# A change to a kernel

A Trainium2 kernel in raw Bass. Each change is traced through the code before it is run; then its result is given, and at the end why.

## The inputs

From the reference program:

~~~python
D_MODEL = 1024
BATCH = 1
SEQ = 2048
DEPTH = 1
DEC_BATCH = 1
DEC_SEQ = 32
PAST_LEN = 2048
CHUNK = 64
POOL_WINDOWS = (2, 4, 8, 16)
N_POOL_GROUPS = 4
POOL_GROUP_DIM = 128
POOL_WIDTH = N_POOL_GROUPS * POOL_GROUP_DIM
POOL_OUT_GROUP = D_MODEL // N_POOL_GROUPS
POOL_BUF = max(POOL_WINDOWS) - 1
N_HEADS = 8
N_KV_HEADS = 2
HEAD_DIM = 64
Q_GROUP = N_HEADS // N_KV_HEADS
ATTN_WIDTH = N_HEADS * HEAD_DIM
KV_WIDTH = N_KV_HEADS * HEAD_DIM
WINDOW = 128
WINDOW_CHUNKS = WINDOW // CHUNK
ROPE_DIM = HEAD_DIM // 4
ROPE_THETA = 500000.0
D_FF = 4 * D_MODEL
RMS_EPS = 1e-6
IN_WIDTH = POOL_WIDTH + ATTN_WIDTH + 2 * KV_WIDTH + 2 * D_MODEL
kernel_name = "hybrid_pool_swa_sink_streaming_step"
_drawn_inputs = setup_inputs
def setup_inputs(seed: int = 0) -> dict:
    key = jax.random.key(seed)
    ks = jax.random.split(key, 20)
    f32 = jnp.float32
    kv_buf = min(WINDOW, PAST_LEN)
    n = lambda k, s, sc: jax.random.normal(k, s, f32) * sc
    return {
        "x_prompt": n(ks[0], (BATCH, SEQ, D_MODEL), 1.0),
        "x_sample": n(ks[1], (DEC_BATCH, DEC_SEQ, D_MODEL), 1.0),
        "cache_k": n(ks[2], (DEPTH, DEC_BATCH, kv_buf, N_KV_HEADS, HEAD_DIM), 1.0),
        "cache_v": n(ks[3], (DEPTH, DEC_BATCH, kv_buf, N_KV_HEADS, HEAD_DIM), 1.0),
        "state_pool": n(ks[4], (DEPTH, DEC_BATCH, POOL_BUF, POOL_WIDTH), 1.0),
        "norm_mix": 1.0 + n(ks[5], (DEPTH, D_MODEL), 0.02),
        "w_in": n(ks[6], (DEPTH, D_MODEL, IN_WIDTH), D_MODEL ** -0.5),
        "sinks": n(ks[7], (DEPTH, N_HEADS), 0.5),
        "w_pool": n(ks[8], (DEPTH, N_POOL_GROUPS, POOL_GROUP_DIM, POOL_OUT_GROUP), POOL_GROUP_DIM ** -0.5),
        "pool_scale": 1.0 + n(ks[9], (DEPTH, D_MODEL), 0.02),
        "w_attn_up": n(ks[10], (DEPTH, ATTN_WIDTH, D_MODEL), ATTN_WIDTH ** -0.5),
        "w_out": n(ks[11], (DEPTH, D_MODEL, D_MODEL), D_MODEL ** -0.5),
        "norm_mlp": 1.0 + n(ks[12], (DEPTH, D_MODEL), 0.02),
        "w_up": n(ks[13], (DEPTH, D_MODEL, D_FF), D_MODEL ** -0.5),
        "w_down": n(ks[14], (DEPTH, D_FF, D_MODEL), D_FF ** -0.5),
        "norm_final": 1.0 + n(ks[15], (D_MODEL,), 0.02),
    }
def setup_inputs(seed=0):
    import zlib
    import numpy as np
    out = dict(_drawn_inputs(seed))
    spreads = {}
    factors = {'sinks': 8.0, 'pool_scale': 6.159, 'norm_mlp': 3.367, 'norm_final': 2.844}
    for name, (base, spread) in spreads.items():
        noise = np.random.default_rng([zlib.crc32(name.encode()), seed]).standard_normal(out[name].shape)
        drawn = base * np.exp(spread * noise) if base else spread * noise
        out[name] = __import__('jax').numpy.asarray(drawn.astype(out[name].dtype))
    for name, factor in factors.items():
        out[name] = (out[name] * factor).astype(out[name].dtype)
    return out
~~~

## The kernel

This version passes the check below. Parts that the changes do not touch are left out, as marked.

~~~python
from contextlib import ExitStack
import numpy as np
import concourse.bass as bass
from concourse import mybir
F32 = mybir.dt.float32
F32R = mybir.dt.float32r
ALU = mybir.AluOpType
ACT = mybir.ActivationFunctionType
AX = mybir.AxisListType.X
P = 128
D = 1024
KD = D // P
SEQ, DEC = 2048, 32
TB = 512
NB = SEQ // TB
CH = 64
NC = TB // CH
NT = TB // P
HD = 64
NJ = 4
# ... lines 21 to 25 left out
DFF = 4096
NQ = DFF // D
WIDTH = P * KD
CMAX = TB + DEC
# ... lines 30 to 32 left out
EPS = 1e-6
SCALE = HD ** -0.5
# ... lines 35 to 42 stand in the diff
UNITS = M_MLP + 2 * KD * NQ
AO_WIDTH = (NJ + 1) * P
RAW = 4
K_HALF = TB // 2 + CH
ROT = HD // 4
PARTNERS = [(p + ROT // 2) % ROT if p < ROT else p for p in range(32)]
# ... lines 49 to 55 stand in the diff
PHASES = 2 * NQ
ORDER = [(0, 1), (0, 5), (1, 1), (1, 5), (0, 2), (1, 2), (0, 6), (0, 3), (1, 6), (1, 3), (0, 7), (1, 7), (2, 5), (0, 4),
         (2, 2), (1, 4), (2, 1), (3, 5), (3, 1), (3, 2), (2, 6), (2, 3), (3, 6), (3, 3), (2, 7), (3, 7), (2, 4), (3, 4)]
NT7 = len(ORDER)
TOKENS = PHASES * NT7
RING = 8
QUAD = {1: 0, 5: 1, 3: 2, 7: 3, 6: 4, 2: 5, 4: 6}
SUM = {5: 0, 6: 1, 7: 2, 3: 3}
SPLIT_PHASES = (0, 2, 4, 6, 7)
WIN = [("qkv", 0), ("qkv", 2), ("qkv", 4), ("xp", 0), ("xp", 2)] + [("gp", m) for m in (0, 2, 4, 6)] + [
    ("ga", m) for m in (0, 2, 4, 6)]
NPAIR = len(WIN)
GATES = NPAIR - 4
# ... lines 69 to 75 left out
        at = 7 * (GATES + m // 2) + 9.2 + 2 * (m % 2)
# ... lines 77 to 81 left out
MTOK = [tok for _, tok in mixer_tokens()]
NM = len(MTOK)
TT = NM + TOKENS
def place_of(key):
    return next(i for i, at in enumerate(KEYS) if at >= key)
ATT_AT = [place_of(31 + 4 * n) for n in range(NC + 2)]
# ... lines 88 to 103 stand in the diff
          y0, y123, k_new, v_new, p_new, k_old_out, v_old_out, ks_new, vs_new, ps_new):
    with ExitStack() as ctx:
        def sem(name):
            return ctx.enter_context(nc.semaphore(name))
        class Signal:
            def __init__(self, name, items):
                self.sem = sem(name)
                self.count = {item: n + 1 for n, item in enumerate(items)}
        def cols(b):
            return CMAX if b == 0 else TB
# ... lines 114 to 120 left out
        def place(name, shape, at, dt=F32):
# ... lines 122 to 126 left out
        hT = own("hT", [P, KD, CMAX])
# ... lines 128 to 130 left out
        rms, acc = own("rms", [P, CMAX]), own("acc", [P, CMAX])
# ... lines 132 to 158 left out
        wring = place("wring", [P, RING, 2, QW], at_w, F32R)
# ... lines 160 to 164 left out
        work = place("work", [P, 5, CMAX], at_z)
# ... lines 166 to 178 left out
        def mix_set(p):
            return x_set if p % 2 else mid_set if p < GATES else att_set
        n_split = len(SPLIT_PHASES) * PAIRS
        sums_d = nc.dram_tensor("weight_sums", [PHASES * PAIRS, P, 4, QW], F32, kind="Internal").ap()
        split_d = nc.dram_tensor("weight_split", [n_split, P, 3, 2, QW], F32, kind="Internal").ap()
        mix_sums_d = nc.dram_tensor("mix_sums", [NPAIR, P, QW], F32, kind="Internal").ap()
        mix_split_d = nc.dram_tensor("mix_split", [NPAIR, P, 3, 2, QW], F32, kind="Internal").ap()
# ... lines 186 to 192 left out
        g_mix, p_scale, g_mlp, g_fin = (vec[:, i * KD:(i + 1) * KD] for i in range(4))
        eps = eps_tile[:, :]
        smax, negm, sinkd, esink, rsum, den, rden = (columns[:, i, :] for i in range(7))
        prod = [ctx.enter_context(nc.psum_tensor(f"prod{i}", [P, 2, 512], F32)) for i in range(2)]
        auxA = ctx.enter_context(nc.psum_tensor("auxA", [P, 2, 512], F32))
        auxB = ctx.enter_context(nc.psum_tensor("auxB", [P, 2, 512], F32))
        def pview(t, b):
            return t[:, 0:2, 0:CMAX // 2] if b == 0 else t[:, 0:1, 0:TB]
        def sview(ap, b):
            return ap[:, 0:cols(b)].rearrange("p (s n) -> p s n", s=2 if b == 0 else 1)
        def f(ap):
            return ap.bitcast(F32)
# ... lines 205 to 243 left out
        ring_in = [sem(f"ring_in{i}") for i in range(RING)]
        set_out = [sem(f"set_out{i}") for i in range(2)]
        mix_out = [sem(f"mix_out{i}") for i in range(2)]
# ... lines 247 to 250 left out
        down_added = sem("down_added")
# ... lines 252 to 257 left out
        def tile_at(kind, b, k):
            if kind == "x" or (kind, b) == ("h", 0):
                return k
            return ORD[k] if kind == "h" or b == 0 else FK[k]
        s_sq = Signal("squared", [(*n, k) for n in norms for k in range(KD)])
# ... lines 263 to 270 left out
        s_fg = Signal("final_gained", [(b, tile_at("f", b, k)) for b in blocks[:-1] for k in range(KD)])
# ... lines 272 to 295 left out
        s_gz = Signal("gate_scaled", [(0, kind, m) for kind in ("gp", "ga") for m in range(KD)])
# ... lines 297 to 299 left out
        s_ga = Signal("attn_gate", tiles)
        s_gat = Signal("attn_gated", tiles)
        s_mrg = Signal("merged", tiles)
        s_mH = Signal("merged_high", tiles)
        s_mL = Signal("merged_low", tiles)
        s_h = Signal("h_added", [(b, m) for b in blocks for m in (range(KD) if b == 0 else ORD)])
        pairs = [(p,) for p in range(PHASES * PAIRS)]
        split_pairs = [(p,) for (p,) in pairs if p // PAIRS in SPLIT_PHASES]
        s_S = Signal("weights_summed", pairs)
# ... lines 309 to 315 stand in the diff
        gain_pairs = [(*n, j) for n in gained for j in range(PAIRS)]
        s_xr = Signal("x_normed", [(b, m) for b in later for m in ORD])
        s_g = Signal("gained", [(*n, m) for n in gained for m in ORD])
# ... lines 319 to 335 left out
        s_add = Signal("down_product_added", [(b, q, j, r) for b in later for q in range(NQ) for j, r in ORDER if r != 2])
        def wait(eng, signal, *item):
            eng.wait_ge(signal.sem, signal.count[item])
# ... lines 339 to 342 left out
        raw_at, raw_count, raw_free = {}, {}, {}
        at, landed, holder = 0, [0] * (2 * RAW), {}
        for item in splits:
            width = 1 if item[0] == "tok" else 2
            slot = at % (2 * RAW)
# ... lines 348 to 354 left out
        for b in later:
            for i in range(TT):
                if presplit(i):
                    landed[((b - 1) * TT + i) % RING] += 16
                    ring_count[b, i] = landed[((b - 1) * TT + i) % RING]
        set_count, landed = {}, [0, 0]
        for p in range(PHASES * PAIRS):
# ... lines 362 to 368 stand in the diff
                found += [(b + 1, i) for i in range(max(lo - TT, 0), hi - TT) if not presplit(i)]
# ... lines 370 to 372 left out
        def ring_slot(b, i):
            return ((b - 1) * TT + i) % RING
        def wait_split_low(eng, *item):
            eng.wait_ge(w_low, split_no[item])
        def wait_raw(eng, *item):
            eng.wait_ge(raw_in[raw_at[item]], raw_count[item])
# ... lines 379 to 388 left out
        def wait_place(eng, b, i):
            eng.wait_ge(prod_done, UNITS + (b - 1) * TT + i + 1)
        def wait_token(eng, b, t):
            wait_place(eng, b, NM + t)
        def hid(q, i):
            return 8 * q + i + 1
        def inverse(kind, b):
            return acc if kind == "f" or (kind == "x" and b > 0) else rms
        def squares_bank(kind, b):
            return (kind == "h" and b > 0) or (kind == "x" and b > 1) or (kind == "f" and b > 0)
        def squares(kind, b, k):
            if (kind, b) == ("x", 0):
                return hT[:, k, :]
# ... lines 402 to 407 stand in the diff
            def raw_place_free(*item):
                for before in raw_free[item]:
                    wait_split_low(sp, *before)
                    if before[0] == "plain":
                        wait(sp, s_S, before[2] // 2)
                    if before[0] == "mix" and MIXER[before[2]][0] in ("qkv", "xp", "gp", "ga"):
                        wait(sp, s_MS, WIN.index((MIXER[before[2]][0], MIXER[before[2]][1] // 2 * 2)))
            def load_mixer_unit(i):
                raw_place_free("mix", 0, i)
                w, slot = unit_width(i), raw_at["mix", 0, i]
                sp.dma_start(raw[:, slot // 2, 0:w], weights[i, :, 0:w]).then_inc(raw_in[slot], 16)
            def load_plain_unit(n):
                raw_place_free("plain", 0, n)
                slot = raw_at["plain", 0, n]
                sp.dma_start(raw[:, slot // 2, :], weights[plain_row(n), :, :]).then_inc(raw_in[slot], 16)
            def quarter(row, half):
                return weights[row, :, half * QW:(half + 1) * QW]
            def raw_source(i):
                if i >= NM:
                    ph, k = divmod(i - NM, NT7)
                    j, r = ORDER[k]
                    if r in (1, 2, 4):
                        return quarter(mlp_row(ph // 2, ph % 2, j + PAIRS if r == 4 else j), r != 1)
                    return sums_d[ph * PAIRS + j, :, SUM[r], :]
# ... lines 432 to 438 stand in the diff
                return weights[row, :, NJ * P:AO_WIDTH] if tok[0] == "pool" else weights[row, :, 0:NJ * P]
            def load_raw_token(b, i):
                raw_place_free("tok", b, i)
# ... lines 442 to 456 stand in the diff
                sp.dma_start(xT[:, k, :], x0[:, k, :]).then_inc(x_first[k], 16)
            load_mixer_unit(1)
            sp.dma_start(cst[:, :], consts).then_inc(const_in, 16)
            load_mixer_unit(2)
            sp.dma_start(rope_0[:, :, 0:TB], tables[:, :, 0:TB]).then_inc(rope_in, 16)
            sp.dma_start(rope_0[:, :, TB:CMAX], tables[:, :, SEQ:SEQ + DEC]).then_inc(rope_in, 16)
# ... lines 463 to 479 left out
            for b in later:
                for i in range(-RING if b == 1 else 0, TT):
                    if (b, i) == (1, -RING):
                        for p in (NPAIR - 2, NPAIR - 1):
                            sp.wait_ge(mix_out[p % 2], mix_count(p))
                    if (b, i) == (1, 4 - RING):
                        sp.wait_ge(set_out[0], set_count[PHASES * PAIRS - 2])
                    for at in raw_tokens(b, ahead - (b - 1) * TT, i + 14):
                        load_raw_token(*at)
# ... lines 489 to 504 stand in the diff
                    t = i - NM
                    if b + 1 < NB and 0 <= t < NT7 and t % 3 == 2 and t // 3 < KD:
                        k = t // 3
                        if k == 0:
                            wait(sp, s_h, b, KD - 1)
                        sp.dma_start(xT[:, k, 0:TB], x123[b, :, k, :]).then_inc(x_in, 16)
            sp.wait_ge(copy_out, 32)
        @block.tensor
        def _(pe):
# ... lines 514 to 711 left out
            def mixer(b):
                for i, tok in enumerate(MTOK):
# ... lines 714 to 717 left out
                    if tok[0] == "att":
# ... lines 719 to 725 stand in the diff
                    if i in ATT_AT:
                        attention(b, ATT_AT.index(i))
            def plain_up(q):
                for i in range(KD):
                    if i >= 2:
                        pe.wait_ge(relu_done, hid(q, i - 2))
# ... lines 732 to 742 left out
            def plain_down(q):
                for i in range(KD):
                    if i >= 2:
                        pe.wait_ge(down_added, hid(q, i - 2))
                    else:
                        pe.wait_ge(relu_done, hid(q, KD - 2 + i))
                    wait_split_low(pe, "plain", 0, 16 * q + KD + i)
                    wslot = wm[:, i % 2]
                    for n, k in enumerate(ORD):
                        if i == 0:
# ... lines 753 to 759 stand in the diff
                j, r = ORDER[k]
                i = NM + ph * NT7 + k
# ... lines 762 to 834 left out
        def _(act):
            def copy(out, in_, scale=1.0):
                return nc.scalar.activation(out, in_, ACT.Copy, scale=scale)
            def split_high(i):
                wait_raw(act, "mix", 0, i)
                w = unit_width(i)
                copy(wm[:, i % 2, 0, 0:w], raw[:, raw_at["mix", 0, i] // 2, 0:w]).then_inc(w_high, 1)
            def split_high_plain(n):
                wait_raw(act, "plain", 0, n)
                copy(wm[:, n % 2, 0, :], raw[:, raw_at["plain", 0, n] // 2, :]).then_inc(w_high, 1)
            def split_high_token(b, i):
# ... lines 846 to 854 stand in the diff
                    if k == 0:
                        wait(act, s_sum, *norms[at - 1])
                        if kind == "f" and b + 1 < NB:
                            wait(act, s_xr, b + 1, ORD[KD - 1])
                    if k >= 2:
                        wait(act, s_acc, kind, b, k - 1)
                elif at and k >= 2:
                    wait(act, s_acc, kind, b, max(1, k - 2))
                elif at:
                    wait(act, s_acc, *norms[at - 1], KD - 1)
                nc.scalar.activation(sview(squares(kind, b, k), b if kind != "x" or b == 0 else 1),
                                     sview(src[:, tile_at(kind, b, k), :], b if kind != "x" or b == 0 else 1),
                                     ACT.Square).then_inc(s_sq.sem, 1)
# ... lines 868 to 871 left out
            def gained_high(kind, b, k):
                src, gain = (xT, g_mix) if kind == "x" else (hT, g_mlp)
# ... lines 874 to 924 left out
            def merged_high(b, m):
                if (b, m) == (0, 0):
                    act.wait_ge(mix_out[0], mix_count(GATES - 1))
                if b > 0 and m == 0:
                    wait(act, s_pL, b, G - 1)
                wait(act, s_mrg, b, m)
                copy(midH[:, m, 0:cols(b)], hT[:, m, 0:cols(b)], 0.5).then_inc(s_mH.sem, 1)
# ... lines 932 to 943 left out
            def gain(kind, b, m):
                j = m % PAIRS
                src, by = (xT, g_mix) if kind == "x" else (hT, g_mlp)
                if kind == "x":
                    wait(act, s_xr, b, m)
                    if b > 1 and m in (0, 1):
                        wait(act, s_L2, b - 1, NQ - 1, m + 2)
                elif m == 0:
                    wait(act, s_gat, b, KD - 1)
                    wait(act, s_pL, b, G - 1)
                if m < PAIRS and j >= 2:
                    wait(act, s_gL5, kind, b, j - 2)
                to = z(j, 0, 2) if m < PAIRS else z(j, 3, 7, 3)
                copy(to, halves(src[:, m, 0:TB]), by[:, m:m + 1]).then_inc(s_g.sem, 1)
            def gain_high(kind, b, m):
                j = m % PAIRS
                if m < PAIRS:
                    wait(act, T1_of[kind], kind, b, j)
                    copy(n7H[:, 0:2, j, :], z(j, 1, 3)).then_inc(s_gH2.sem, 1)
                else:
                    wait(act, T4_of[kind], kind, b, j)
                    copy(n7H[:, 2:7, j, :], z(j, 3, 8)).then_inc(s_gH5.sem, 1)
            def mix_sums_high(p):
                s_, high, _ = mix_set(p)
                wait(act, s_MS, p)
                if p >= 2:
# ... lines 970 to 976 stand in the diff
                wait(act, s_MH, p)
                act.dma_start(mix_split_d[p, :, :, 0, :], f(high[:, :, :])).then_inc(mix_out[p % 2], 16)
                wait(act, s_ML, p)
                act.dma_start(mix_split_d[p, :, :, 1, :], f(low[:, :, :])).then_inc(mix_out[p % 2], 16)
            def step_0(i):
# ... lines 982 to 989 left out
                if kind == "qkv" and m <= NJ:
                    if m == NJ:
                        wait(act, s_q, 0, 0)
                    copy(sview(work[:, Q_TILE[m % NJ], :], 0), pview(prod[i % 2], 0)).then_inc(s_tmp.sem, 1)
                if kind == "gp":
                    wait(act, s_gz, 0, "gp", m)
                    gate = hT[:, m, :]
                    nc.scalar.activation(gate, gate, ACT.Tanh, scale=0.5).then_inc(s_gp.sem, 1)
                if kind == "ga":
                    wait(act, s_gz, 0, "ga", m)
                    gate = work[:, m % 2, :]
                    nc.scalar.activation(gate, gate, ACT.Tanh, scale=0.5).then_inc(s_ga.sem, 1)
                if kind == "ao":
                    merged_high(0, m)
                if kind == "out":
                    wait(act, s_h, 0, m)
                    gained_high("h", 0, m)
                    square("h", 0, m, hT)
                if i == 6:
                    copy_v(0)
# ... lines 1010 to 1019 stand in the diff
                    store_carry(0)
            def tanh(out, in_):
                return nc.scalar.activation(out, in_, ACT.Tanh, scale=0.5)
            def win_step(b, p, r):
                kind, m = WIN[p]
                first, second = mix_tiles(p)
# ... lines 1026 to 1049 left out
            def win_gate(b, p, r):
                kind, m = WIN[p]
                if kind in ("gp", "ga"):
                    done = s_gp if kind == "gp" else s_ga
                    first, second = mix_tiles(p)
# ... lines 1055 to 1060 left out
            def mixer_step(b, i):
# ... lines 1062 to 1069 left out
                if tok[0] == "out" and tok[2]:
                    m = ORD[tok[1]]
                    wait(act, s_h, b, m)
# ... lines 1073 to 1079 stand in the diff
                if i == TRANSPOSE_AT:
                    copy_v(b)
                    if b == NB - 1:
# ... lines 1083 to 1089 left out
            def sums_high(p):
                st, split = p % 2, p // PAIRS in SPLIT_PHASES
                s_, high, _ = mlp_sets[st]
# ... lines 1093 to 1135 left out
            def plain_down(q):
                for i in range(KD):
# ... lines 1138 to 1157 stand in the diff
                    wait(act, s_L2, b, q, j - 2)
                elif q > 0:
# ... lines 1160 to 1162 left out
                copy(z(j, 1, 2), bank_a(j).unsqueeze(1)).then_inc(s_z1.sem, 1)
# ... lines 1164 to 1184 left out
            def up_step(b, q, k):
# ... lines 1186 to 1237 left out
                if k == 27:
                    square_z3(b, q, 2)
                    high5(b, q, 3)
                    high2(b, q, 2)
# ... lines 1242 to 1253 stand in the diff
                    if k == 2:
                        act.wait_ge(x_in, 16 + 128 * b)
                    square("x", b + 1, k // 3, xT)
                if q < NQ - 1:
                    return
                if b + 1 < NB:
# ... lines 1260 to 1269 stand in the diff
            for k in range(KD):
# ... lines 1271 to 1276 left out
            for b in blocks:
                if b == 0:
# ... lines 1279 to 1282 left out
                    for q in range(NQ):
# ... lines 1284 to 1289 stand in the diff
                for i in range(NM):
                    wait_place(act, b, i)
                    mixer_step(b, i)
                for q in range(NQ):
                    for k in range(NT7):
                        wait_token(act, b, 2 * q * NT7 + k)
# ... lines 1296 to 1307 left out
        def _(dve):
# ... lines 1309 to 1323 left out
            def split_low_token(b, i):
                dve.wait_ge(w_high, split_no["tok", b, i])
                slot, w = wring[:, ring_slot(b, i)], token_width(i)
# ... lines 1327 to 1330 left out
            def add_square(kind, b, k):
                wait(dve, s_sq, kind, b, k)
                n = cols(b)
                if k == 1:
                    if (kind, b) == ("f", 0):
                        wait(dve, s_xr, 1, ORD[KD - 1])
                    tt(acc[:, 0:n], squares(kind, b, 0)[:, 0:n], squares(kind, b, 1)[:, 0:n], ALU.add).then_inc(s_acc.sem, 1)
                elif k > 1:
                    wait(dve, s_acc, kind, b, k - 1)
                    tt(acc[:, 0:n], acc[:, 0:n], squares(kind, b, k)[:, 0:n], ALU.add).then_inc(s_acc.sem, 1)
            def invert(kind, b):
                r = inverse(kind, b)[:, 0:cols(b)]
# ... lines 1343 to 1349 stand in the diff
                    ins.then_inc(s_r.sem, 1)
            def gained_low(kind, b, k):
                src, gain = (xT, g_mix) if kind == "x" else (hT, g_mlp)
# ... lines 1353 to 1425 left out
            def xp_out(m):
                src, to = pview(prod[m % 2], 0), xb_0[:, m, :]
                tt(to[:, 16:16 + 272], src[:, 0, :], rms[:, 0:272], ALU.mult)
                tt(to[:, 16 + 272:XW], src[:, 1, 0:240], rms[:, 272:TB], ALU.mult)
                tt(to[:, XWMAX - DEC:XWMAX], src[:, 1, 240:272], rms[:, TB:CMAX], ALU.mult).then_inc(s_xb.sem, 1)
            def scale_gate(m, to):
                tt(sview(to, 0), pview(prod[m % 2], 0), sview(rms, 0), ALU.mult).then_inc(s_gz.sem, 1)
            def gate_pool(b, m):
                if b == 0:
                    wait(dve, s_pp, b, m)
                wait(dve, s_gp, b, m)
                h = sview(hT[:, m, :], b)
                up = pview(auxA if m % 2 else auxB, 0) if b == 0 else auxB[:, m % 2:m % 2 + 1, :]
                stt(out=h, in0=h, scalar=1.0, in1=up, op0=ALU.add, op1=ALU.mult).then_inc(s_pool.sem, 1)
            def merge(b, m):
                n = cols(b)
                wait(dve, s_ga, b, m)
                t = work[:, m % 2, :] if b == 0 else gate_tile(m)
                up = pview(prod[m % 2], 0) if b == 0 else auxA[:, m % 2:m % 2 + 1, :]
                stt(out=sview(t, b), in0=sview(t, b), scalar=1.0, in1=up, op0=ALU.add, op1=ALU.mult).then_inc(s_gat.sem, 1)
                wait(dve, s_gat, b, m)
                wait(dve, s_pool, b, m)
                stt(out=hT[:, m, 0:n], in0=hT[:, m, 0:n], scalar=p_scale[:, m:m + 1], in1=t[:, 0:n],
                    op0=ALU.mult, op1=ALU.add).then_inc(s_mrg.sem, 1)
            def merged_low(b, m):
                n = cols(b)
                wait(dve, s_mH, b, m)
                stt(out=midL[:, m, 0:n], in0=hT[:, m, 0:n], scalar=0.5, in1=f(midH[:, m, 0:n]),
                    op0=ALU.mult, op1=ALU.subtract).then_inc(s_mL.sem, 1)
# ... lines 1455 to 1460 left out
            def gain_first(kind, b, j):
                wait(dve, s_g, kind, b, j)
                tt(z(j, 2, 3), z(j, 1, 2), z(j, 0, 1), ALU.subtract).then_inc(T1_of[kind].sem, 1)
            def gain_rest(kind, b, j):
                wait(dve, s_g, kind, b, j + PAIRS)
                tt(z(j, 4, 5), z(j, 3, 4), z(j, 0, 1), ALU.subtract).then_inc(T3_of[kind].sem, 1)
                gain_second(kind, b, j)
                wait(dve, s_gT2, kind, b, j)
                tt(z(j, 7, 8), z(j, 6, 7), z(j, 5, 6), ALU.add).then_inc(T4_of[kind].sem, 1)
# ... lines 1470 to 1473 left out
            def gain_first_low(kind, b, j):
                wait(dve, T1_of[kind], kind, b, j)
                wait(dve, s_gH2, kind, b, j)
                low(n7L[:, 0:2, j, :], z(j, 1, 3), n7H[:, 0:2, j, :]).then_inc(s_gL2.sem, 1)
            def gain_rest_low(kind, b, j):
                wait(dve, T4_of[kind], kind, b, j)
                wait(dve, s_gH5, kind, b, j)
                low(n7L[:, 2:7, j, :], z(j, 3, 8), n7H[:, 2:7, j, :]).then_inc(s_gL5.sem, 1)
            def mix_sums_low(p):
                s_, high, low_ = mix_set(p)
                wait(dve, s_MH, p)
                low(low_[:, :, :], s_[:, 0:3, :], high[:, :, :]).then_inc(s_ML.sem, 1)
            def step_0(i):
# ... lines 1487 to 1490 left out
                if i == NJ + 1:
                    v = work[:, 1, :]
                    wait(dve, s_q, 0, 1)
                    tt(sview(v, 0), pview(prod[i % 2], 0), sview(rms, 0), ALU.mult).then_inc(s_vn.sem, 1)
                if kind == "xp":
                    xp_out(m)
                if kind == "gp":
                    scale_gate(m, hT[:, m, :])
                if kind == "ga":
                    scale_gate(m, work[:, m % 2, :])
                if kind == "ao":
                    merge(0, m)
                if kind == "out":
                    if m == 0:
                        dve.wait_ge(x_again, 16)
                    tt(sview(hT[:, m, :], 0), sview(xT[:, m, :], 0), pview(prod[i % 2], 0), ALU.add).then_inc(s_h.sem, 1)
# ... lines 1507 to 1512 left out
                    split_low_plain(i + 2 - M_MLP)
                if kind == "out":
                    gained_low("h", 0, m)
                    add_square("h", 0, m)
                if kind == "ao":
                    merged_low(0, m)
                if i == 0:
                    invert("x", 0)
                if i == 1:
                    scale_angles()
                if i in ROTATE_0:
# ... lines 1524 to 1531 stand in the diff
                    wait(dve, s_m1, b, p)
                    wait(dve, s_m0, b, p)
                    tt(first, first, prod[p % 2][:, 1, :], ALU.add).then_inc(s_m01.sem, 1)
# ... lines 1535 to 1537 left out
            def mixer_step(b, i):
# ... lines 1539 to 1557 left out
                if tok[0] == "out" and tok[2]:
# ... lines 1559 to 1564 left out
                    else:
                        gain_rest("h", b, j)
                        add_square("h", b, tok[1])
# ... lines 1568 to 1575 stand in the diff
                    norm_probs(b, ATT_AT.index(i))
            def sums_low(n):
                p = n // 2
                if n % 2 == 0 and p // PAIRS in SPLIT_PHASES:
                    wait(dve, s_SH, p)
                    s_, high, low_ = mlp_sets[p % 2]
# ... lines 1582 to 1606 left out
            def plain_down(q):
                for i in range(KD):
                    m, n = ORD[i], 16 * q + KD + i
# ... lines 1610 to 1628 stand in the diff
                tt(z(j, 0, 2), z(j, 0, 2), banks_cb(j), ALU.add).then_inc(s_t1.sem, 1)
            def relu_z01(b, q, j):
                wait(dve, s_t1, b, q, j)
                stt(out=z(j, 0, 2), in0=z(j, 0, 2), scalar=0.0, in1=halves(rms[:, 0:TB]), op0=ALU.max,
                    op1=ALU.mult).then_inc(s_y01.sem, 1)
# ... lines 1634 to 1739 left out
            def down_step(b, q, k):
# ... lines 1741 to 1746 left out
                if q == 1 and b + 1 < NB and k in (8, 12, 16, 20):
                    invert_part("x", b + 1, k // 4 - 2)
                if q < NQ - 1:
# ... lines 1750 to 1764 stand in the diff
                gained_low("x", 0, k)
# ... lines 1766 to 1795 left out
        def _(pool):
# ... lines 1797 to 1801 left out
            def sums(s_, first, second, signal):
                a11, a12 = raw[:, first, 0:QW], raw[:, first, QW:2 * QW]
                a21, a22 = raw[:, second, 0:QW], raw[:, second, QW:2 * QW]
                link(tt(s_[:, 2, :], a11, a21, ALU.subtract))
                link(tt(s_[:, 1, :], s_[:, 2, :], a22, ALU.subtract))
                tt(s_[:, 0, :], s_[:, 1, :], a11, ALU.subtract)
                tt(s_[:, 3, :], a12, s_[:, 1, :], ALU.add).then_inc(signal.sem, 1)
            def sum_weights(p):
                wait_raw(pool, "plain", 0, 2 * p)
                wait_raw(pool, "plain", 0, 2 * p + 1)
                if p >= 2:
# ... lines 1813 to 1821 stand in the diff
                    wait(pool, s_nL, "x", 0, KD - 1)
# ... lines 1823 to 1829 stand in the diff
                if b == 0:
# ... lines 1831 to 1911 left out
    for at in range(0, P, half):
# ... lines 1913 to 1920 left out
    def cols(at):
        return np.arange(at, at + P)
# ... lines 1923 to 1932 left out
        "ga": lambda m: tile(w_in, cols(ga0 + m * P)),
        "ao": lambda m: tile(up_rows, cols(m * P)),
# ... lines 1935 to 1938 left out
    for kind, m in MIXER:
# ... lines 1940 to 1983 left out
    first = token_major(got["y0"])
# ... lines 1985 to 1992 left out
~~~

## The check

Each version is built for the chip and then run in the instruction-level simulator with its race detector on. The run must end, and the outputs must be finite and agree with the reference within bounds. A version can fail by a data race, a semaphore race, a deadlock, NaN or inf, wrong values, a read of memory that it has not written, or a refusal by the build. The simulator fills memory that was never written with NaN and refuses most reads of bytes that still belong to an earlier tile.

## Change 1, to the kernel above

~~~diff
--- before.py
+++ after.py
@@ -35,8 +35,8 @@
 MASKED = -1e30
 ORD = [0, 4, 1, 5, 2, 6, 3, 7]
 MIXER = [("qkv", m) for m in range(6)] + [("xp", m) for m in range(G)] + [("gp", m) for m in range(KD)]
-for m in range(0, KD, 2):
-    MIXER += [("ga", m), ("ga", m + 1), ("ao", m), ("ao", m + 1)]
+for m in range(KD):
+    MIXER += [("ga", m), ("ao", m)]
 MIXER += [("out", m) for m in range(KD)]
 M_MLP = len(MIXER)
 M_OUT = M_MLP - KD
@@ -49,7 +49,7 @@
 POOLED = KD - G
 ATT0 = 8
 Q_TILE = (0, 1, 3, 4)
-ROTATE_0 = (2, 3, 5, 6, 7)
+ROTATE_0 = (1, 2, 3, 4, 6)
 HT = TB // 2
 QW = 4 * P
 PAIRS = 4
@@ -88,16 +88,21 @@
 TRANSPOSE_AT = place_of(28)
 ROTATE_AT = [place_of(key) for key in (7, 13, 15, 20, 23)]
 POOLED_AT = [place_of(key) for key in (33, 40, 49, 58)]
-Y_AT = [place_of(key) for key in (13, 17, 21, 25)]
-GAIN_AT = (6, 10, 14, 19)
+Y_AT = [place_of(key) for key in (17, 21, 25, 29)]
+GAIN_AT = (5, 10, 15, 20)
+SUMS_AT, PARTS_AT = (0, 1, 3, 5), (1, 2, 4, 6)
+FINAL_DOWN, FINAL_AT = 4, (0, 2, 4, 6)
+FINAL_SUM = 8
 CARRY_AT = place_of(72)
 RELOAD_AT = place_of(75)
 MERGED_AT = {m: MTOK.index(("att", m)) for m in range(KD)}
-SUM_UNITS = [2 * p if p < GATES else 2 * GATES + 4 * (p - GATES) for p in range(NPAIR)]
+SUM_UNITS = [(2 * p, 2 * p + 1) if p < GATES else (4 * p - 2 * GATES, 4 * p - 2 * GATES + 2) for p in range(NPAIR)]
+SUM_STEP = [second + 1 for _, second in SUM_UNITS]
+WHOLE_SUMS = (2, 3)
 FK = [0, 1, 4, 5, 2, 3, 6, 7]
 def presplit(i):
     if i < NM:
-        return MTOK[i][0] == "win" and MTOK[i][2] in (5, 6, 7)
+        return MTOK[i][0] == "win" and MTOK[i][2] in (5, 6, 7) and MTOK[i][1] not in WHOLE_SUMS
     ph, k = divmod(i - NM, NT7)
     return ph in SPLIT_PHASES and ORDER[k][1] in (5, 6, 7)
 def build(nc, x0, x123, weights, consts, vectors, tables, state_s, kcache_t, vcache, kold, vold,
@@ -309,7 +314,8 @@
         s_SH = Signal("weight_sums_high", split_pairs)
         s_SL = Signal("weight_sums_low", split_pairs)
         mix_pairs = [(p,) for p in range(NPAIR)]
-        s_MS, s_MH, s_ML = (Signal(f"mix_weights_{n}", mix_pairs) for n in ("summed", "high", "low"))
+        s_MS = Signal("mix_weights_summed", mix_pairs)
+        s_MH, s_ML = (Signal(f"mix_weights_{n}", [(p,) for (p,) in mix_pairs if p not in WHOLE_SUMS]) for n in ("high", "low"))
         gained = []
         for b in later:
             gained += [("x", b), ("h", b)]
@@ -362,7 +368,7 @@
             landed[p % 2] += 48 if p // PAIRS in SPLIT_PHASES else 16
             set_count[p] = landed[p % 2]
         def mix_count(p):
-            return 48 * (p // 2 + 1)
+            return sum(32 if n in WHOLE_SUMS else 48 for n in range(p % 2, p + 1, 2))
         def raw_tokens(b, lo, hi):
             found = [(b, i) for i in range(max(lo, 0), min(hi, TT)) if not presplit(i)]
             if hi > TT and b + 1 < NB:
@@ -402,6 +408,13 @@
             if squares_bank(kind, b):
                 return acc if k == 0 else auxA[:, 1, :]
             return (sq_f if (kind, b) == ("f", 0) else sq_0)[:, k % 2, :]
+        def split_source(i):
+            if i >= NM:
+                ph, k = divmod(i - NM, NT7)
+                j, r = ORDER[k]
+                return split_d[SPLIT_PHASES.index(ph) * PAIRS + j, :, SUM[r], :, :]
+            _, p, r = MTOK[i]
+            return mix_split_d[p, :, SUM[r], :, :]
         block = ctx.enter_context(nc.Block())
         @block.sync
         def _(sp):
@@ -432,7 +445,12 @@
                 tok = MTOK[i]
                 if tok[0] == "win":
                     row, r = MIXER.index(WIN[tok[1]]), tok[2]
-                    return mix_sums_d[tok[1], :, :] if r == 3 else quarter(row + (r == 4), r != 1)
+                    if r in (5, 6, 7):
+                        return mix_split_d[tok[1], :, SUM[r], 0, :]
+                    if r == 3:
+                        return mix_sums_d[tok[1], :, :]
+                    first, second = SUM_UNITS[tok[1]]
+                    return quarter(second if r == 4 else first, r != 1)
                 if tok[0] == "out":
                     return quarter(M_OUT + ORD[tok[1]], tok[2])
                 row = MIXER.index(("ao", tok[1]))
@@ -442,15 +460,8 @@
                 slot, w = raw_at["tok", b, i], token_width(i)
                 sp.dma_start(rawq[:, slot, 0:w], raw_source(i)).then_inc(raw_in[slot], 16)
             def load_split_token(b, i):
-                if i >= NM:
-                    ph, k = divmod(i - NM, NT7)
-                    j, r = ORDER[k]
-                    src = split_d[SPLIT_PHASES.index(ph) * PAIRS + j, :, SUM[r], :, :]
-                else:
-                    _, p, r = MTOK[i]
-                    src = mix_split_d[p, :, SUM[r], :, :]
                 slot = ring_slot(b, i)
-                sp.dma_start(f(wring[:, slot, :, :]), src).then_inc(ring_in[slot], 16)
+                sp.dma_start(f(wring[:, slot, :, :]), split_source(i)).then_inc(ring_in[slot], 16)
             sp.dma_start(vec[:, :], vectors).then_inc(vec_in, 16)
             load_mixer_unit(0)
             for k in range(KD):
@@ -489,16 +500,16 @@
                     ahead = max(ahead, (b - 1) * TT + i + 14)
                     nb, n = (b, i + RING) if i + RING < TT else (b + 1, i + RING - TT)
                     if nb < NB and presplit(n):
-                        if i >= 0:
-                            wait_place(sp, b, i)
-                        load_split_token(nb, n)
+                        if i < 0:
+                            load_split_token(nb, n)
                     if i == 0:
                         if b == 1:
                             wait_plain(sp, 2 * KD * NQ - 1)
-                            sp.wait_ge(set_out[1], set_count[PHASES * PAIRS - 1])
                         else:
-                            wait_place(sp, b - 1, TT - 1)
+                            wait_place(sp, b - 1, TT - 6)
                         sp.dma_start(rope_b[:, :, :], tables[:, :, b * TB:(b + 1) * TB]).then_inc(rope_in, 16)
+                    if (b, i) == (1, TRANSPOSE_AT):
+                        sp.wait_ge(set_out[1], set_count[PHASES * PAIRS - 1])
                     if i == RELOAD_AT:
                         wait(sp, s_pv, b, NC - 1)
                         sp.dma_start(xT[:, :, 0:TB], x123[b - 1, :, :, :]).then_inc(x_again, 16)
@@ -719,7 +730,7 @@
                         att_token(b, i, tok[1])
                     if tok[0] == "out":
                         out_token(b, i, *tok[1:])
-                    if i == 3:
+                    if i == FINAL_SUM:
                         sum_squares("f", b - 1)
                     if i == TRANSPOSE_AT:
                         transpose_v(b)
@@ -753,7 +764,7 @@
                             pe.wait_ge(hid_low, hid(q, n))
                         ins = three(prod[i % 2], 0, wslot, k * P, midH, midL, k, n == 0, n == KD - 1)
                     ins.then_inc(prod_done, 1)
-                    if (q, i) == (0, 0):
+                    if (q, i) == (0, 2):
                         sum_squares("x", 1)
             def token(b, ph, k, kps):
                 q, down = divmod(ph, 2)
@@ -846,9 +857,15 @@
                 wait_raw(act, "tok", b, i)
                 w = token_width(i)
                 copy(wring[:, ring_slot(b, i), 0, 0:w], rawq[:, raw_at["tok", b, i], 0:w]).then_inc(w_high, 1)
+            def load_split_token(b, i):
+                slot = ring_slot(b, i)
+                act.dma_start(f(wring[:, slot, :, :]), split_source(i)).then_inc(ring_in[slot], 16)
             def weights_ahead(b, i):
                 for at in raw_tokens(b, i + RING, i + RING + 1):
                     split_high_token(*at)
+                nb, n = (b, i + RING) if i + RING < TT else (b + 1, i + RING - TT)
+                if nb < NB and presplit(n):
+                    load_split_token(nb, n)
             def square(kind, b, k, src):
                 at = norms.index((kind, b))
                 if squares_bank(kind, b):
@@ -970,7 +987,10 @@
                     act.wait_ge(mix_out[p % 2], mix_count(p - 2))
                 else:
                     wait(act, s_nL, "x", 0, KD - 1)
-                copy(high[:, :, :], s_[:, 0:3, :]).then_inc(s_MH.sem, 1)
+                if p in WHOLE_SUMS:
+                    act.dma_start(mix_split_d[p, :, :, 0, :], s_[:, 0:3, :]).then_inc(mix_out[p % 2], 16)
+                else:
+                    copy(high[:, :, :], s_[:, 0:3, :]).then_inc(s_MH.sem, 1)
                 act.dma_start(mix_sums_d[p], s_[:, 3, :]).then_inc(mix_out[p % 2], 16)
             def mix_sums_out(p):
                 _, high, low = mix_set(p)
@@ -1010,10 +1030,10 @@
                 if i == 10:
                     store_kv(0)
                 attention(0, i - ATT0)
-                if i - 1 in SUM_UNITS:
-                    mix_sums_high(SUM_UNITS.index(i - 1))
-                if i - 2 in SUM_UNITS:
-                    mix_sums_out(SUM_UNITS.index(i - 2))
+                if i in SUM_STEP:
+                    mix_sums_high(SUM_STEP.index(i))
+                if i - 1 in SUM_STEP and SUM_STEP.index(i - 1) not in WHOLE_SUMS:
+                    mix_sums_out(SUM_STEP.index(i - 1))
                 if i in (8, 12, 16, 20):
                     pooled_high(0, (8, 12, 16, 20).index(i))
                 if i == 22:
@@ -1073,7 +1093,9 @@
                     gain("h", b, m)
                     square("h", b, tok[1], hT)
                     gain_high("h", b, m)
-                if i == 4:
+                if i in FINAL_AT:
+                    final_square(b - 1, FINAL_DOWN + FINAL_AT.index(i))
+                if i == FINAL_SUM + 1:
                     root("f", b - 1)
                 if i in Y_AT:
                     store_y(b - 1, Y_AT.index(i))
@@ -1138,20 +1160,17 @@
                     n = 16 * q + KD + i
                     wait_plain(act, n)
                     plain_split_ahead(n + 2)
-                    if (q, i) == (0, 1):
+                    if (q, i) == (0, 3):
                         root("x", 1)
                     if q == NQ - 1:
-                        m = ORD[i]
-                        if 3 <= i <= 6:
-                            gain_high("x", 1, i - 3)
-                            gain_high("x", 1, i + 1)
-                        if 2 <= i <= 5:
-                            gain("x", 1, i - 2)
-                            gain("x", 1, i + 2)
-                        act.wait_ge(down_added, hid(q, i))
-                        square("f", 0, i, hT)
-                        wait(act, s_sq, "f", 0, i)
-                        copy(hT[:, m, :], hT[:, m, :], g_fin[:, m:m + 1]).then_inc(s_fg.sem, 1)
+                        if i in PARTS_AT:
+                            gain_high("x", 1, PARTS_AT.index(i))
+                            gain_high("x", 1, PARTS_AT.index(i) + PAIRS)
+                        if i in SUMS_AT:
+                            gain("x", 1, SUMS_AT.index(i))
+                            gain("x", 1, SUMS_AT.index(i) + PAIRS)
+                        if 2 <= i < 2 + FINAL_DOWN:
+                            final_square(0, i - 2)
                     sums_step(n)
             def copy_p1(b, q, j):
                 if j >= 2:
@@ -1242,12 +1261,16 @@
                     square_z3(b, q, 3)
                     high2(b, q, 3)
             def final_square(b, n):
-                m = FK[n]
-                wait(act, s_add, b, NQ - 1, m % PAIRS, 3 if m < PAIRS else 4)
+                m = tile_at("f", b, n)
+                if b == 0:
+                    act.wait_ge(down_added, hid(NQ - 1, n))
+                else:
+                    wait(act, s_add, b, NQ - 1, m % PAIRS, 3 if m < PAIRS else 4)
                 square("f", b, n, hT)
                 if b + 1 < NB:
                     wait(act, s_sq, "f", b, n)
-                    copy(hT[:, m, 0:TB], hT[:, m, 0:TB], g_fin[:, m:m + 1]).then_inc(s_fg.sem, 1)
+                    h = hT[:, m, 0:cols(b)]
+                    copy(h, h, g_fin[:, m:m + 1]).then_inc(s_fg.sem, 1)
             def down_step(b, q, k):
                 weights_ahead(b, NM + (2 * q + 1) * NT7 + k)
                 if q == 0 and b + 1 < NB and k % 3 == 2 and k // 3 < KD:
@@ -1260,10 +1283,10 @@
                     for j, at in enumerate(GAIN_AT):
                         if k in (at, at + 1):
                             gain("x", b + 1, j + PAIRS * (k - at))
-                        if k in (at + 1, at + 2):
-                            gain_high("x", b + 1, j + PAIRS * (k - at - 1))
+                        if k in (at + 2, at + 3):
+                            gain_high("x", b + 1, j + PAIRS * (k - at - 2))
                 for n, at in enumerate((8, 10, 14, 16, 22, 24, 27, 27)):
-                    if k == at:
+                    if k == at and (n < FINAL_DOWN or b + 1 == NB):
                         final_square(b, n)
             split_high(0)
             act.wait_ge(vec_in, 16)
@@ -1284,6 +1307,8 @@
                         plain_up(q)
                         plain_down(q)
                     act.wait_ge(set_out[0], set_count[PHASES * PAIRS - 2])
+                    for p in (NPAIR - 2, NPAIR - 1):
+                        act.wait_ge(mix_out[p % 2], mix_count(p))
                     for at in raw_tokens(1, 4, RING):
                         split_high_token(*at)
                     continue
@@ -1343,7 +1368,7 @@
                 wait(dve, s_root, kind, b)
                 nc.vector.reciprocal(r, r).then_inc(s_r.sem, 1)
             def invert_part(kind, b, part):
-                r = inverse(kind, b)[:, part * P:(part + 1) * P]
+                r = inverse(kind, b)[:, part * P:cols(b) if part == NT - 1 and kind == "f" else (part + 1) * P]
                 wait(dve, s_root, kind, b)
                 ins = nc.vector.reciprocal(r, r)
                 if part == NT - 1:
@@ -1524,8 +1549,8 @@
                     rotate(0, ROTATE_0.index(i))
                 if 0 <= i - ATT0 < nchunks(0):
                     norm_probs(0, i - ATT0)
-                if i - 1 in SUM_UNITS:
-                    mix_sums_low(SUM_UNITS.index(i - 1))
+                if i in SUM_STEP and SUM_STEP.index(i) not in WHOLE_SUMS:
+                    mix_sums_low(SUM_STEP.index(i))
             def win_step(b, p, r):
                 first, second = mix_tiles(p)
                 if r == 3:
@@ -1568,8 +1593,10 @@
                         gain_rest_low("h", b, j)
                 if tok[0] == "att":
                     merged_low(b, tok[1])
-                if i == 4:
-                    invert("f", b - 1)
+                if i in FINAL_AT:
+                    add_square("f", b - 1, FINAL_DOWN + FINAL_AT.index(i))
+                if FINAL_SUM < i <= FINAL_SUM + NT:
+                    invert_part("f", b - 1, i - FINAL_SUM - 1)
                 if i in ROTATE_AT:
                     rotate(b, ROTATE_AT.index(i))
                 if i in ATT_AT and ATT_AT.index(i) < NC:
@@ -1610,19 +1637,17 @@
                     wait_plain(dve, n)
                     tt(sview(hT[:, m, :], 0), sview(hT[:, m, :], 0), pview(prod[i % 2], 0), ALU.add).then_inc(down_added, 1)
                     plain_split_ahead(n + 2)
-                    if (q, i) == (0, 2):
+                    if (q, i) == (0, 4):
                         invert("x", 1)
                     if q == NQ - 1:
-                        if 3 <= i <= 6:
-                            gain_first_low("x", 1, i - 3)
-                            gain_rest_low("x", 1, i - 3)
-                        if 2 <= i <= 5:
-                            gain_first("x", 1, i - 2)
-                            gain_rest("x", 1, i - 2)
-                        if i >= 2:
-                            add_square("f", 0, i - 1)
-                        if i == KD - 1:
-                            add_square("f", 0, i)
+                        if i in PARTS_AT:
+                            gain_first_low("x", 1, PARTS_AT.index(i))
+                            gain_rest_low("x", 1, PARTS_AT.index(i))
+                        if i in SUMS_AT:
+                            gain_first("x", 1, SUMS_AT.index(i))
+                            gain_rest("x", 1, SUMS_AT.index(i))
+                        if 4 <= i < 3 + FINAL_DOWN:
+                            add_square("f", 0, i - 3)
                     sums_low(n)
             def add_cb(b, q, j):
                 wait(dve, s_z0, b, q, j)
@@ -1750,15 +1775,16 @@
                     return
                 if b + 1 < NB:
                     for j, at in enumerate(GAIN_AT):
-                        if k == at:
+                        if k == at + 1:
                             gain_first("x", b + 1, j)
-                        if k == at + 1:
+                        if k == at + 2:
                             gain_rest("x", b + 1, j)
+                        if k == at + 3:
                             gain_first_low("x", b + 1, j)
-                        if k == at + 2:
+                        if k == at + 4:
                             gain_rest_low("x", b + 1, j)
                 for n, at in ((1, 11), (2, 15), (3, 17), (4, 23), (5, 25), (6, 27), (7, 27)):
-                    if k == at:
+                    if k == at and (n < FINAL_DOWN or b + 1 == NB):
                         add_square("f", b, n)
             split_low(0)
             for k in range(KD):
@@ -1813,9 +1839,9 @@
                     pool.wait_ge(set_out[p % 2], set_count[p - 2])
                 sums(mlp_sets[p % 2][0], raw_at["plain", 0, 2 * p] // 2, raw_at["plain", 0, 2 * p + 1] // 2, s_S)
             def sum_mix_weights(p):
-                u = SUM_UNITS[p]
-                wait_raw(pool, "mix", 0, u)
-                wait_raw(pool, "mix", 0, u + 1)
+                first, second = SUM_UNITS[p]
+                wait_raw(pool, "mix", 0, first)
+                wait_raw(pool, "mix", 0, second)
                 if p >= 2:
                     pool.wait_ge(mix_out[p % 2], mix_count(p - 2))
                 elif p == 1:
@@ -1823,7 +1849,7 @@
                     wait(pool, s_sq, "x", 0, KD - 1)
                 if p >= GATES and p % 2 == 0:
                     wait(pool, s_pv, 0, NC)
-                sums(mix_set(p)[0], raw_at["mix", 0, u] // 2, raw_at["mix", 0, u + 1] // 2, s_MS)
+                sums(mix_set(p)[0], raw_at["mix", 0, first] // 2, raw_at["mix", 0, second] // 2, s_MS)
             def pooling(b, g):
                 w = XWMAX if b == 0 else XW
                 x, diff, sq = by_block(b, xb_0, xb_b)[:, g, :], by_block(b, diff_0, diff_b), by_block(b, sq_0, sq_b)
~~~

### Trace

1. The hunks, in order.
- `MIXER` now interleaves `("ga", m), ("ao", m)`; `ROTATE_0` becomes (1,2,3,4,6).
- `Y_AT` and `GAIN_AT` move. New names are `SUMS_AT`, `PARTS_AT`, `FINAL_DOWN`, `FINAL_AT`, `FINAL_SUM`, `SUM_STEP` and `WHOLE_SUMS`. `SUM_UNITS` becomes pairs, and `presplit` excludes pairs 2 and 3.
- `s_MH` and `s_ML` lose pairs 2 and 3, and `mix_count` becomes a sum of 32s and 48s.
- `split_source` is factored out; `raw_source` gains r = 5, 6, 7 and reads `SUM_UNITS`.
- SP issues ring loads only for i < 0; ACT issues the rest on `ring_in`. The rope wait and the `set_out[1]` wait move.
- PE sums the squares of "f" at 8, and those of "x" at (0, 2).
- ACT: whole pairs are sent straight from `s_`; mix sums are keyed by `SUM_STEP`; final squares are split over two blocks; mix waits are added before block 1.
- DVE: `invert_part` of "f" in four parts; squares and gains move.
- Pool: sums take `first` and `second`.

2. Unit numbers. qkv holds 0-5, xp 6-9 and gp 10-17. Before the change, ga0, ga1, ao0, ao1 were 18, 19, 20, 21. Now ga m is 18+2m and ao m is 19+2m: ga0 = 18, ao0 = 19, ga1 = 20, ao1 = 21, ga7 = 32, ao7 = 33. `out` still begins at 34. The WIN list has 3 + 2 + 4 + 4 = 13 pairs, so `GATES` = 9.

3. `SUM_UNITS`. For p = 0 it is (0, 1), for p = 8 (16, 17), for p = 9 (36-18, 20) = (18, 20), and for p = 12 (30, 32). These match qkv0/1, gp6/7, ga0/1 and ga6/7. `SUM_STEP` is 2, 4, ..., 18 for p = 0..8, then 21, 25, 29, 33. The rows used by `quarter(second if r == 4 else first, ...)` follow.

4. `WHOLE_SUMS`: does anything read an unwritten plane? For p = 2, `act.dma_start(mix_split_d[p, :, :, 0, :], s_[:, 0:3, :])` moves [P,3,512] into plane 0; plane 1 is never written. `presplit` is false for those tokens, so they take `return mix_split_d[tok[1], :, SUM[r], 0, :]`, which reads plane 0 only. SP reads it after `sp.wait_ge(mix_out[p % 2], mix_count(p))` for the last pairs, whose totals include pairs 2 and 3. That closes the question.

5. Do the `mix_out` totals agree? Even set: p0 48, p2 32 (80), p4 48 (128), p6 48 (176), p8 48 (224). Each pair posts 16 per DMA. The pair's `mix_sums_high` posts one (two for a whole pair) and `mix_sums_out` posts two for a split pair. `mix_count(8)` is 224 and agrees with the DMAs. Pool's `pool.wait_ge(mix_out[p % 2], mix_count(p - 2))` keeps `s_` from being overwritten early.

6. When are those increments issued, compared with who waits? ACT's `step_0` ends with `if i in SUM_STEP: mix_sums_high(...)` and then `if i - 1 in SUM_STEP ...: mix_sums_out(...)`. For p = 8, high comes at step 18 and posts 16, bringing the even total to 192. The two remaining DMAs of p = 8 come from `mix_sums_out(8)` at step 19.

Another consumer is `merged_high`: `if (b, m) == (0, 0): act.wait_ge(mix_out[0], mix_count(GATES - 1))`, thus at least 224. It is called from `if kind == "ao": merged_high(0, m)`. The unit of ao0 is now 19, and this branch stands earlier in the same `step_0` body than the `mix_sums_out` branch.

7. Is `kind` really that of unit i? The assignment is among the left-out lines. The printed `if kind == "qkv" and m <= NJ` copies `prod[i % 2]` into `Q_TILE[m % NJ]`, and DVE's `i == NJ + 1` handles unit 5, the v tile. The index is the unit's own. So at i = 19 ACT waits for 224 while at most 192 has been issued. The missing 32 come from two `act.dma_start` calls later in ACT's own stream. The Trainium skill's PSUM page describes the ScalarE queue as strict FIFO, and its DMA page has a semaphore wait happen on the issuing sequencer before dispatch. ACT therefore cannot reach them.

8. Can another engine supply the 32? `mix_out` is incremented only in `mix_sums_high` and `mix_sums_out`, both ACT, in the printed lines. Pair 10, the next even one, is summed at step 25, later still. Under the old order `mix_sums_out(8)` ran at 16+2 = 18 and ao0 at 20, so the wait could be met. The new order and the later `SUM_STEP` together close the loop.

9. PSUM bank parity under the new order. `scale_gate` reads `prod[m % 2]` and `merge` reads `prod[m % 2]`, while the readers for the v unit and for `out` use `prod[i % 2]`. Now ga units are all even and ao units all odd, so ao0 (19) and ga1 (20) no longer match if PE writes by unit parity. The PE writes of block 0 are left out, so this stays open; it could give wrong values or a bank race on prod[0] around unit 20.

10. The ring loads moved to ACT: is the slot free? `weights_ahead(b, i)` runs in `down_step` after `wait_token`, and the mixer loop has `wait_place(act, b, i)` before `mixer_step`. The load for i + 8 reuses the slot that token i has just released. The final inverse covers 0:128, 128:256, 256:384 and 384:544 for b = 0, which is all of CMAX. `final_square` for b = 0 waits `hid(3, n)` for n = 0..7, with tile order ORD, matching `plain_down`.

11. Weighing. The wait at ACT step 19 is certain on every schedule: 224 required, 192 issuable. ACT stops in block 0, so DVE's `merged_low` waiting on `s_mH`, then PE's next products, stop behind it. The parity question of step 9 could raise a race or bad data around the same units, but it depends on unseen PE lines. The forecast is a deadlock.

Verdict before the run: it deadlocks (chance of passing: 4 in 100).

### Result

The version failed with a data race.

~~~text
PsumBankConflict: PSUM bank conflict (core 0): DVE READ(prod0) and the earlier PE WRITE(prod0) both use PSUM bank 0, partitions 0-31, and nothing orders them: the earlier instruction is PE instruction #1044 and engine DVE is only synchronized with PE instructions through #1037.
Prior Instruction I-3337 :  PE Matmult out=[dt.float32@prod0_set:[[1024, 128], [1, 272]]] in=[dt.float32r@nH_64_set+544:[[4352, 128], [1, 272]], dt.float32r@wm_86_set+128:[[4096, 128], [1, 128]]] start_tensor_calc=False stop_tensor_calc=False tile_size=(128, 128) tile_position=(0, 0) 
Current Instruction I-28227 : DVE TensorScalarPtr wait:S[attn_gate]>=1 out=[dt.float32@work_93_set:[[2720, 128], [1, 544]]] in=[dt.float32@work_93_set:[[2720, 128], [1, 544]], 1, dt.float32@prod0_set:[[1024, 128], [512, 2], [1, 272]]] op0=AluOpType.add reverse0=False op1=AluOpType.mult reverse1=False apply_transpose=False is_tensor_scalar_addr=False is_scalar_tensor_tensor=True is_tensor_tensor_scan=False negate_second_output=False  update:S[attn_gated]++1
~~~

## Trying a fix

Step 9 found it: in the message DVE's `merge` for ao0, unit 19, reads `prod0` while PE writes it, likely for ga1. Gate readers need the unit's parity. The `mix_out[0]` wait of steps 6 and 7 also needs `mix_sums_out(8)` issued before `merged_high`.

~~~diff
--- before.py
+++ after.py
@@ -1020,4 +1020,6 @@
                     gate = work[:, m % 2, :]
                     nc.scalar.activation(gate, gate, ACT.Tanh, scale=0.5).then_inc(s_ga.sem, 1)
+                if i - 1 in SUM_STEP and SUM_STEP.index(i - 1) not in WHOLE_SUMS:
+                    mix_sums_out(SUM_STEP.index(i - 1))
                 if kind == "ao":
                     merged_high(0, m)
@@ -1033,6 +1035,4 @@
                 if i in SUM_STEP:
                     mix_sums_high(SUM_STEP.index(i))
-                if i - 1 in SUM_STEP and SUM_STEP.index(i - 1) not in WHOLE_SUMS:
-                    mix_sums_out(SUM_STEP.index(i - 1))
                 if i in (8, 12, 16, 20):
                     pooled_high(0, (8, 12, 16, 20).index(i))
@@ -1454,6 +1454,6 @@
                 tt(to[:, 16 + 272:XW], src[:, 1, 0:240], rms[:, 272:TB], ALU.mult)
                 tt(to[:, XWMAX - DEC:XWMAX], src[:, 1, 240:272], rms[:, TB:CMAX], ALU.mult).then_inc(s_xb.sem, 1)
-            def scale_gate(m, to):
-                tt(sview(to, 0), pview(prod[m % 2], 0), sview(rms, 0), ALU.mult).then_inc(s_gz.sem, 1)
+            def scale_gate(unit, to):
+                tt(sview(to, 0), pview(prod[unit % 2], 0), sview(rms, 0), ALU.mult).then_inc(s_gz.sem, 1)
             def gate_pool(b, m):
                 if b == 0:
@@ -1467,5 +1467,5 @@
                 wait(dve, s_ga, b, m)
                 t = work[:, m % 2, :] if b == 0 else gate_tile(m)
-                up = pview(prod[m % 2], 0) if b == 0 else auxA[:, m % 2:m % 2 + 1, :]
+                up = pview(prod[MIXER.index(("ao", m)) % 2], 0) if b == 0 else auxA[:, m % 2:m % 2 + 1, :]
                 stt(out=sview(t, b), in0=sview(t, b), scalar=1.0, in1=up, op0=ALU.add, op1=ALU.mult).then_inc(s_gat.sem, 1)
                 wait(dve, s_gat, b, m)
@@ -1521,7 +1521,7 @@
                     xp_out(m)
                 if kind == "gp":
-                    scale_gate(m, hT[:, m, :])
+                    scale_gate(i, hT[:, m, :])
                 if kind == "ga":
-                    scale_gate(m, work[:, m % 2, :])
+                    scale_gate(i, work[:, m % 2, :])
                 if kind == "ao":
                     merge(0, m)
~~~

Every ga unit is even and every ao unit odd, so the readers now follow the bank that PE likely fills; gp keeps its parity. At step 19 ACT issues the two missing stores before waiting for 224, and their `s_ML` comes from DVE's step 18, which needs nothing later from ACT. The unprinted PE waits, or a fault in the final squares or ring loads that block 0 hid, could still fail. Chance of passing: 77 in 100.

The patched version passed the check.

The run confirms the bank indices and that block 0 now gets past the wait for 224; it was not run on a chip. The patch cures the race. The try called ga1 only likely. PE's mixer lines are left out, but the write in the message reads `nH`, and the next unit after ga0 that fills `prod0` is unit 20, so the product is ga1's. No run tested the moved `mix_sums_out` alone. The move covers every split pair, so ACT waits for `s_ML` earlier in those steps too, although only pair 8 needs it.

## Why change 1 failed

The deciding rule is the message's: nothing orders the two accesses. The Trainium skill's PSUM page says a TensorE write with a VectorE read on one bank and quadrant raises `PSUM_COLLISION` when they overlap. The old order ga0, ga1, ao0, ao1 = 18 to 21 kept `m % 2 == i % 2`, which protected these lines; `scale_gate` had the twin fault for odd ga m. A chip (not run) would also take the wrong product, so it is harmed.

For the stall, an engine cannot meet its own wait with increments that it issues only later in its stream.

The trace in hindsight. Step 9 had the cause but left it open for PE's unseen writes. Printed consumers show the parity: `pview(prod[i % 2], 0)` for the v unit and for `out`, and ACT's copy of `prod[i % 2]`.

Step 11 then ranked the stall first. `merge(0, 0)` needs ACT's `s_ga` from unit 18, not ACT's step 19, so DVE can reach the conflict whether or not ACT stalls. Its claim that PE's next products stop behind ACT was too broad: the message shows PE writing `prod0` for unit 20 before DVE read it for ao0, so the stall could stop PE only after that write.

The stall arithmetic of steps 6 and 7 recounts, with the last 32 issued by ACT later in its own step 19. No run reached that deadlock: the race came first, and the patched version removes both at once: the stall by placing `mix_sums_out(8)` ahead of `merged_high(0, 0)` in step 19, the race by taking the bank index of `merge` and `scale_gate` from the unit.

To carry over. When a unit list is reordered, recompute for every consumer whether a bank index taken from the tile number (`m % 2`) still equals the one taken from the unit number (`i % 2`). When two faults stand, rank them by what each engine needs to reach its own.
